# A change to a kernel

A Trainium2 kernel in raw Bass. Each change is traced through the code before it is run; then its result is given, and at the end why.

## The inputs

From the reference program:

~~~python
D_MODEL = 2048
BATCH = 1
SEQ = 256
DEPTH = 2
N_MIXERS = 2
N_MOBA = (DEPTH + 1) // 2
N_RET = DEPTH // 2
MOBA_HEAD_DIM = 128
MOBA_HEADS = D_MODEL // MOBA_HEAD_DIM
MOBA_BLOCK = 256
MOBA_TOPK = 3
MOBA_Q_CHUNK = 32
ROPE_THETA = 10000.0
RET_HEADS = max(4, D_MODEL // 256)
RET_QK_DIM = D_MODEL // RET_HEADS
RET_V_DIM = 2 * D_MODEL // RET_HEADS
RET_CHUNK = 256
GN_EPS = 1e-5
FFN_DIM = 256 * ((8 * D_MODEL // 3 + 255) // 256)
CONV_WIDTH = 3
LN_EPS = 1e-5
DEEPNORM_ALPHA = (2 * DEPTH) ** 0.25
DEEPNORM_BETA = (8 * DEPTH) ** -0.25
PAD_MULT = math.lcm(MOBA_BLOCK, RET_CHUNK, MOBA_Q_CHUNK)
kernel_name = "moba_retnet_convffn_deepnorm_hybrid"
_drawn_inputs = setup_inputs
def setup_inputs(seed: int = 0) -> dict:
    key = jax.random.key(seed)
    ks = jax.random.split(key, 14)
    D, F = D_MODEL, FFN_DIM
    nrm = lambda k, shape, scale: jax.random.normal(k, shape, jnp.float32) * scale
    return {
        "x": nrm(ks[0], (BATCH, SEQ, D), 1.0),
        "moba_wqkv": nrm(ks[1], (N_MOBA, D, 3 * D), D ** -0.5),
        "moba_wo": nrm(ks[2], (N_MOBA, D, D), D ** -0.5 * DEEPNORM_BETA),
        "ret_wq": nrm(ks[3], (N_RET, D, RET_HEADS * RET_QK_DIM), D ** -0.5),
        "ret_wk": nrm(ks[4], (N_RET, D, RET_HEADS * RET_QK_DIM), D ** -0.5),
        "ret_wv": nrm(ks[5], (N_RET, D, RET_HEADS * RET_V_DIM), D ** -0.5),
        "ret_wg": nrm(ks[6], (N_RET, D, RET_HEADS * RET_V_DIM), D ** -0.5),
        "ret_wo": nrm(ks[7], (N_RET, RET_HEADS * RET_V_DIM, D),
                      (RET_HEADS * RET_V_DIM) ** -0.5 * DEEPNORM_BETA),
        "ffn_w_in": nrm(ks[8], (DEPTH, D, 2 * F), D ** -0.5),
        "ffn_conv_w": nrm(ks[9], (DEPTH, CONV_WIDTH, 2 * F), CONV_WIDTH ** -0.5),
        "ffn_conv_b": nrm(ks[10], (DEPTH, 2 * F), 0.01),
        "ffn_w_out": nrm(ks[11], (DEPTH, F, D), F ** -0.5 * DEEPNORM_BETA),
        "ln_g": 1.0 + nrm(ks[12], (DEPTH, 2, D), 0.02),
        "ln_b": nrm(ks[13], (DEPTH, 2, D), 0.02),
    }
def setup_inputs(seed=0):
    import zlib
    import numpy as np
    out = dict(_drawn_inputs(seed))
    spreads = {}
    factors = {'ffn_conv_b': 8.0}
    for name, (base, spread) in spreads.items():
        noise = np.random.default_rng([zlib.crc32(name.encode()), seed]).standard_normal(out[name].shape)
        drawn = base * np.exp(spread * noise) if base else spread * noise
        out[name] = __import__('jax').numpy.asarray(drawn.astype(out[name].dtype))
    for name, factor in factors.items():
        out[name] = (out[name] * factor).astype(out[name].dtype)
    return out
~~~

## The kernel

This version passes the check below. Parts that the changes do not touch are left out, as marked.

~~~python
from contextlib import ExitStack
import concourse.bass as bass
import numpy as np
from concourse import mybir
F32 = mybir.dt.float32
F32R = mybir.dt.float32r
ALU = mybir.AluOpType
ACT = mybir.ActivationFunctionType
AX_X = mybir.AxisListType.X
P = 128
D = 2048
SEQ = 256
DEPTH = 2
TT = SEQ // P
KT = D // P
COLS = 512
CK = 2
CHUNK = CK * COLS
RING = 4
HEADS = D // P
GROUP = COLS // P
GROUPS = HEADS // GROUP
RHEADS = 8
RDK = D // RHEADS
F = 256 * ((8 * D // 3 + 255) // 256)
FT = F // P
FSTEPS = F // COLS
NBLK = D // COLS
ALPHA = float((2 * DEPTH) ** 0.25)
EPS = 1e-5
NEG = -3.0e38
PIECE = CK * P
PIECES = D // PIECE
NORM_ORDER = [(0, 0)] + [one for p in range(PIECES - 1) for one in ((0, p + 1), (1, p))] + [(1, PIECES - 1)]
NORMS = len(NORM_ORDER)
STORES = [(0, slice(c, c + COLS)) for c in range(0, D, COLS)] + [
    (1, slice(c, c + COLS)) for c in range(0, D - COLS, COLS)] + [
    (1, slice(c, c + PIECE)) for c in range(D - COLS, D, PIECE)]
HOLD = 2
TOKENS, FEATURES = (0, 0), (32, 48)
SLOT = CHUNK + 64
AHEAD = 4
IDLE = 18
IDLE_FIRST = 12
FIRST_DONE = [None, 1, 3, 4, 5]
XCH = KT // CK
RCH = 2 * D // P // CK
HCH = FT // CK
XQ, RQ = XCH // RING, RCH // RING
OQ = 2 * HCH // RING
Q_ATTN = 0
Q_ATTN_LOOP = Q_ATTN + XQ
Q_WO = Q_ATTN_LOOP + GROUPS * 3 * XQ - XQ
Q_FFN0 = Q_WO + NBLK * XQ
Q_OUT0 = Q_FFN0 + 2 * FSTEPS * XQ
Q_RET = Q_OUT0 + NBLK // 2 * OQ
Q_RET_LOOP = Q_RET + XQ
Q_RWO = Q_RET_LOOP + RHEADS * 3 * XQ - XQ
Q_FFN1 = Q_RWO + NBLK * RQ
Q_OUT1 = Q_FFN1 + 2 * FSTEPS * XQ
TURNS = Q_OUT1 + NBLK // 2 * OQ
N_WO = GROUPS
N_FFN0 = N_WO + NBLK // 2
N_OUT0 = N_FFN0 + FSTEPS
N_RET = N_OUT0 + NBLK // 2
N_RWO = N_RET + RHEADS
N_FFN1 = N_RWO + NBLK // 2
N_OUT1 = N_FFN1 + FSTEPS
NB_OUT0 = N_WO + NBLK // 2
NB_RET = NB_OUT0 + NBLK // 2
NB_RWO = NB_RET + RHEADS
NB_OUT1 = NB_RWO + NBLK // 2
NC_FFN0 = GROUPS
NC_RET = NC_FFN0 + FSTEPS
NC_FFN1 = NC_RET + RHEADS
NEXT_TURN = [None, Q_FFN0, Q_RET, Q_FFN1, TURNS]
B_USED = [None, NB_OUT0, NB_RET, NB_OUT1, NB_OUT1 + NBLK // 2]
PART_BEFORE = [None, 0, NORMS, 2 * NORMS, 3 * NORMS]
PIECE_ORDER = [(t, slice(p * PIECE, (p + 1) * PIECE)) for t, p in NORM_ORDER]
def build_trunk(nc, x, weights, attn_tab, causal, ident_in, ret_tab, decay_tab, conv_in, ln_g, ln_b, out):
    with ExitStack() as ctx:
        def sb(name, shape, dt=F32):
            return ctx.enter_context(nc.sbuf_tensor(name, shape, dt))
        def sem(name):
            return ctx.enter_context(nc.semaphore(name))
        h = sb("h", [P, TT, D])
        x_parts = sb("x_parts", [P, KT, 2, SEQ], F32R)
        x_hi, x_lo = x_parts[:, :, 0], x_parts[:, :, 1]
        raw = sb("raw", [P, RING, CK, COLS])
        w_hi = sb("w_hi", [P, RING, SLOT], F32R)
        w_lo = sb("w_lo", [P, RING, SLOT], F32R)
        conv_par = sb("conv_par", [P, DEPTH, 2 * FT, 4])
        ident = sb("ident", [P, P])
        idle_tile = sb("idle_tile", [P, 3 * P], F32R)
        ln_stats = sb("ln_stats", [P, TT, NBLK, 6])
        ln_mv = sb("ln_mv", [P, TT, 2])
        ln_ve = sb("ln_ve", [P, TT])
        ln_rstd = sb("ln_rstd", [P, TT])
        gn_stats = sb("gn_stats", [P, TT, 6])
        gn_mv = sb("gn_mv", [P, TT, 2])
        gn_ve = sb("gn_ve", [P, TT])
        gn_rstd = sb("gn_rstd", [P, TT])
        neg_half = sb("neg_half", [P, TT])
        eps_tile = sb("eps_tile", [P, TT])
        row_max = sb("row_max", [P, TT])
        neg_max = sb("neg_max", [P, 2, TT])
        row_sum = sb("row_sum", [P, 2, TT])
        row_inv = sb("row_inv", [P, 2, TT])
        word = 4
        sb("align", [P, 32])
        arena = sb("arena", [P, 2 * FT * SEQ])
        arena_at = nc.sbuf_base - word * 2 * FT * SEQ
        side = sb("side", [P, 2 * D])
        side_at = nc.sbuf_base - word * 2 * D
        def views(start, *parts):
            size = word * (2 * FT * SEQ if start == arena_at else 2 * D)
            got, at = [], 0
            for name, shape, dt in parts:
                got.append(nc.alloc_sbuf_tensor_at(name, shape, dt, offset=start + at))
                at += word * int(np.prod(shape[1:]))
            assert at <= size, (name, at)
            return got
        ln_gain, ln_bias = views(side_at, ("ln_gain", [P, D], F32), ("ln_bias", [P, D], F32))
        conv_u, conv_g, conv_v = views(side_at, ("conv_u", [P, 4, SEQ], F32), ("conv_g", [P, 4, SEQ], F32),
                                       ("conv_v", [P, 4, SEQ], F32))
        rot_a, rot_b, decay_sb = views(side_at, ("rot_a", [P, 4, SEQ], F32), ("rot_b", [P, 4, SEQ], F32),
                                       ("decay_sb", [P, RHEADS, SEQ], F32))
        o_hi, o_lo, q_t, k_t, v_sb, arot_a, arot_b, acos, asin, mask, probs, probs_t = views(
            arena_at, ("o_hi", [P, HEADS, SEQ], F32R), ("o_lo", [P, HEADS, SEQ], F32R),
            ("q_t", [P, GROUP, SEQ], F32), ("k_t", [P, GROUP, SEQ], F32), ("v_sb", [P, TT, COLS], F32),
            ("arot_a", [P, GROUP, SEQ], F32), ("arot_b", [P, GROUP, SEQ], F32),
            ("acos", [P, SEQ], F32), ("asin", [P, SEQ], F32), ("mask", [P, P], F32),
            ("probs", [P, 2, 3 * P], F32), ("probs_t", [P, 2, 3 * P], F32))
        hid_hi, hid_lo = views(arena_at, ("hid_hi", [P, FT, SEQ], F32R), ("hid_lo", [P, FT, SEQ], F32R))
        y_hi, y_lo, qk_r, rv_sb, gate, gy, s_t, rcos, rsin = views(
            arena_at, ("y_hi", [P, 2 * KT, SEQ], F32R), ("y_lo", [P, 2 * KT, SEQ], F32R),
            ("qk_r", [P, 2, 2, SEQ], F32), ("rv_sb", [P, TT, COLS], F32), ("gate", [P, TT, COLS], F32),
            ("gy", [P, TT, COLS], F32), ("s_t", [P, 3 * P], F32), ("rcos", [P, SEQ], F32),
            ("rsin", [P, SEQ], F32))
        acc_ab, acc_cm = [ctx.enter_context(nc.psum_tensor(n, [P, 4, COLS], F32)) for n in ("acc_ab", "acc_cm")]
        acc_a, acc_b, acc_c, mid = acc_ab[:, 0:2], acc_ab[:, 2:4], acc_cm[:, 0:2], acc_cm[:, 2:4]
        def parts(s, place):
            return [w[:, s, at:at + CHUNK].rearrange("p (k n) -> p k n", k=CK)
                    for w, at in zip((w_hi, w_lo), place)]
        def by_feature(acc):
            return acc.rearrange("p b (f n) -> p (b f) n", n=SEQ)
        def x_bank(p):
            return by_feature((mid, acc_c)[p // 2 % 2])[:, 2 * (p % 2):2 * (p % 2) + 2]
        def merged(*slots):
            out_slots = {}
            for one in slots:
                for s, steps in one.items():
                    out_slots.setdefault(s, []).extend(steps)
            return out_slots
        x_in = [sem(f"x_in{q}") for q in range(NBLK)]
        raw_in = [sem(f"raw_in{s}") for s in range(RING)]
        tables_in = sem("tables_in")
        conv_par_in = sem("conv_par_in")
        ident_in_sem = sem("ident_in_sem")
        ret_tables_in = sem("ret_tables_in")
        ln_params_in = sem("ln_params_in")
        out_stored = sem("out_stored")
        hi_ready = sem("hi_ready")
        lo_ready = sem("lo_ready")
        products = sem("products")
        first_tile = sem("first_tile")
        a_free, b_free, c_free = sem("a_free"), sem("b_free"), sem("c_free")
        x_turned, x_hi_done, x_ready = sem("x_turned"), sem("x_hi_done"), sem("x_ready")
        arot_part, arot_done = sem("arot_part"), sem("arot_done")
        scores, masked, maxed, neg_maxed = sem("scores"), sem("masked"), sem("maxed"), sem("neg_maxed")
        exps, inverted, normed = sem("exps"), sem("inverted"), sem("normed")
        p_turned, p_copied, o_done, o_hi_done, o_ready = (
            sem("p_turned"), sem("p_copied"), sem("o_done"), sem("o_hi_done"), sem("o_ready"))
        conv_copied, conv_start, conv_tap, gelu_done, gated, hid_hi_done, hid_ready = (
            sem("conv_copied"), sem("conv_start"), sem("conv_tap"), sem("gelu_done"), sem("gated"), sem("hid_hi_done"),
            sem("hid_ready"))
        summed, ln_stat, ln_mean, ln_eps, ln_scale, ln_part, ln_done = (
            sem("summed"), sem("ln_stat"), sem("ln_mean"), sem("ln_eps"), sem("ln_scale"),
            sem("ln_part"), sem("ln_done"))
        rrot_part, rrot_done, rscores, decayed, y_done, gn_stat, gn_mean, gn_eps, gn_scale, gn_done = (
            sem("rrot_part"), sem("rrot_done"), sem("rscores"), sem("decayed"), sem("y_done"),
            sem("gn_stat"), sem("gn_mean"), sem("gn_eps"), sem("gn_scale"), sem("gn_done"))
        y_gated, y_turned, y_hi_done, y_ready = (
            sem("y_gated"), sem("y_turned"), sem("y_hi_done"), sem("y_ready"))
        half_set = sem("half_set")
        idle_set = sem("idle_set")
        block = ctx.enter_context(nc.Block())
        def store(engine, i):
            t, cols = STORES[i]
            engine.wait_ge(ln_done, NORMS * 3 + i + 1)
            engine.dma_start(out[t * P:(t + 1) * P, cols], h[:, t, cols]).then_inc(out_stored, 16)
        @block.sync
        def _(sp):
            def load(s, chunk):
                sp.dma_start(raw[:, s], weights[chunk]).then_inc(raw_in[s], 16)
            def load_x(q):
                cols = slice(q * COLS, (q + 1) * COLS)
                sp.dma_start(h[:, :, cols], x[:, cols].rearrange("(t p) n -> p t n", p=P)).then_inc(x_in[q], 16)
            load_x(0)
            load(0, 0)
            load(1, 1)
            load_x(1)
            load(2, 2)
            load(3, 3)
            load_x(2)
            load_x(3)
            with sp.Fori(0, TURNS - 1) as i:
                for s in range(RING):
                    sp.wait_ge(lo_ready, RING * i + (s + 1))
                    sp.dma_start(raw[:, s], weights[bass.ds(RING * i + (RING + s), 1)].rearrange(
                        "a p k n -> p (a k) n")).then_inc(raw_in[s], 16)
            for i in range(0, len(STORES), 2):
                store(sp, i)
        @block.tensor
        def _(pe):
            def multiply_tile(acc, t, s, xh, xl, kt, first):
                o = acc[:, t]
                c = slice(t * P, (t + 1) * P)
                wh, wl = parts(s % RING, TOKENS)
                for k in range(CK):
                    pe.matmul(o, xh[:, kt + k, c], wh[:, k], start=first and k == 0, stop=False,
                              skip_group_check=True)
                    pe.matmul(o, xh[:, kt + k, c], wl[:, k], start=False, stop=False, skip_group_check=True)
                    done = pe.matmul(o, xl[:, kt + k, c], wh[:, k], start=False, stop=True,
                                     skip_group_check=True)
                return done
            def multiply(acc, turn, s, xh, xl, kt, feature_major, first):
                pe.wait_ge(lo_ready, RING * turn + (s % RING + 1))
                if feature_major:
                    wh, wl = parts(s % RING, FEATURES)
                    for k in range(CK):
                        for f in range(4):
                            o = by_feature(acc)[:, f]
                            c = slice(f * P, (f + 1) * P)
                            pe.matmul(o, wh[:, k, c], xh[:, kt + k, :], start=first and k == 0 and f % 2 == 0,
                                      stop=False, skip_group_check=True)
                            pe.matmul(o, wh[:, k, c], xl[:, kt + k, :], start=False, stop=False,
                                      skip_group_check=True)
                            last = pe.matmul(o, wl[:, k, c], xh[:, kt + k, :], start=False, stop=True,
                                             skip_group_check=True)
                else:
                    for t in range(TT):
                        last = multiply_tile(acc, t, s, xh, xl, kt, first)
                last.then_inc(products, 1)
            def product(turn, chunks, acc, free, used, xh, xl, feature_major, slots={}, ready=None, at=0,
                        hold=0):
                if free is not None:
                    pe.wait_ge(free, used)
                for s in range(chunks - hold):
                    if ready is not None:
                        pe.wait_ge(ready[0], ready[1](s))
                    multiply(acc, turn + (at + s) // RING, at + s, xh, xl, CK * s, feature_major, s == 0)
                    for step in slots.get(s, ()):
                        step()
                if hold:
                    for s in range(chunks - hold, chunks):
                        pe.wait_ge(lo_ready, RING * (turn + (at + s) // RING) + ((at + s) % RING + 1))
                        done = multiply_tile(acc, 0, at + s, xh, xl, CK * s, False)
                    done.then_inc(first_tile, 1)
                    for s in range(chunks - hold, chunks):
                        multiply_tile(acc, 1, at + s, xh, xl, CK * s, False).then_inc(products, 1)
            def x_tiles(stage):
                return (x_ready, lambda s: PIECES * stage + s + 1)
            def wide_multiply(acc, turn, s):
                pe.wait_ge(lo_ready, RING * turn + (s % RING + 1))
                wh, wl = parts(s % RING, FEATURES)
                for k in range(CK):
                    for f in range(4):
                        c = slice(f * P, (f + 1) * P)
                        pe.matmul(acc[:, f], wh[:, k, c],
                                  x_parts[:, CK * s + k].rearrange("p a n -> p (a n)"),
                                  start=s == 0 and k == 0, stop=False, skip_group_check=True)
                        last = pe.matmul(acc[:, f, SEQ:2 * SEQ], wl[:, k, c], x_hi[:, CK * s + k, :],
                                         start=False, stop=True, skip_group_check=True)
                last.then_inc(products, 1)
            def wide_product(turn, acc, free, used, slots={}, ready=None):
                pe.wait_ge(free, used)
                for s in range(XCH):
                    if ready is not None:
                        pe.wait_ge(ready[0], ready[1](s))
                    wide_multiply(acc, turn + s // RING, s)
                    for step in slots.get(s, ()):
                        step()
            def turn_piece(stage, p):
                if stage == 0:
                    pe.wait_ge(x_in[p * PIECE // COLS], 16)
                else:
                    pe.wait_ge(ln_done, NORMS * (stage - 1) + NORM_ORDER.index((1, p)) + 1)
                if p >= 4:
                    pe.wait_ge(x_ready, PIECES * stage + p - 3)
                for f in range(CK):
                    for t in range(TT):
                        last = pe.transpose(x_bank(p)[:, f, t * P:(t + 1) * P],
                                            h[:, t, p * PIECE + f * P:p * PIECE + (f + 1) * P], ident[:])
                last.then_inc(x_turned, 1)
            def idle_matmuls(count):
                for _ in range(count):
                    pe.matmul(mid[:, 1, 0:3 * P], idle_tile[:, 0:P], idle_tile[:], start=True, stop=True,
                              skip_group_check=True)
            def first_product(stage, turn, used, wide=False):
                if stage == 0:
                    pe.wait_ge(idle_set, 1)
                    idle_matmuls(IDLE_FIRST)
                    pe.wait_ge(ident_in_sem, 16)
                else:
                    idle_matmuls(IDLE)
                turn_piece(stage, 0)
                turn_piece(stage, 1)
                slots = {s: [lambda p=s + 2: turn_piece(stage, p)] for s in range(PIECES - 2)}
                if wide:
                    wide_product(turn, acc_ab, a_free, used, slots, x_tiles(stage))
                else:
                    product(turn, XCH, acc_a, None if used == 0 else a_free, used, x_hi, x_lo, True, slots,
                            x_tiles(stage))
            def head_scores(g, i):
                pe.wait_ge(arot_done, 2 * g + 2)
                pe.matmul(mid[:, 0, 0:P], q_t[:, i, 0:P], k_t[:, i, 0:P], start=True, stop=True)
                pe.matmul(mid[:, 0, P:3 * P], q_t[:, i, P:SEQ], k_t[:, i, :], start=True,
                          stop=True).then_inc(scores, 1)
            def head_turn(g, i, free=None, count=None):
                hd = GROUP * g + i
                pe.wait_ge(normed, TT * hd + TT)
                if free is not None:
                    pe.wait_ge(free, count)
                for c in range(3):
                    last = pe.transpose(mid[:, 1, c * P:(c + 1) * P], probs[:, i % 2, c * P:(c + 1) * P], ident[:])
                last.then_inc(p_turned, 1)
            def head_values(g, i, free, count):
                hd = GROUP * g + i
                pe.wait_ge(p_copied, hd + 1)
                pe.wait_ge(c_free, g + 1)
                pe.wait_ge(free, count)
                c = slice(i * P, (i + 1) * P)
                pe.matmul(mid[:, 1, 0:SEQ], v_sb[:, 0, c], probs_t[:, i % 2, 0:SEQ], start=True, stop=False,
                          skip_group_check=True)
                pe.matmul(mid[:, 1, P:SEQ], v_sb[:, 1, c], probs_t[:, i % 2, SEQ:3 * P], start=False, stop=True,
                          skip_group_check=True).then_inc(o_done, 1)
            def group(g):
                turn = Q_ATTN_LOOP + 3 * XQ * g
                product(turn, XCH, acc_b, None, None, x_hi, x_lo, True)
                product(turn + XQ, XCH, acc_c, None, None, x_hi, x_lo, False, {
                    3: [lambda: head_scores(g, 0)],
                    5: [lambda: head_turn(g, 0), lambda: head_scores(g, 1)],
                    7: [lambda: head_turn(g, 1, p_copied, GROUP * g + 1), lambda: head_scores(g, 2)]})
                return {0: [lambda: head_values(g, 0, p_copied, GROUP * g + 2)],
                        1: [lambda: head_values(g, 1, o_ready, GROUP * g + 1)],
                        2: [lambda: head_turn(g, 2, o_ready, GROUP * g + 2), lambda: head_scores(g, 3)],
                        3: [lambda: head_values(g, 2, p_copied, GROUP * g + 3)],
                        5: [lambda: head_turn(g, 3, o_ready, GROUP * g + 3)],
                        6: [lambda: head_values(g, 3, p_copied, GROUP * g + 4)]}
            first_product(0, Q_ATTN, 0)
            with pe.Fori(0, GROUPS - 1) as g:
                tail = group(g)
                product(Q_ATTN_LOOP + 2 * XQ + 3 * XQ * g, XCH, acc_a, a_free, g + 1, x_hi, x_lo, True, tail)
            tail = group(GROUPS - 1)
            product(Q_WO, XCH, acc_a, a_free, N_WO, o_hi, o_lo, False, tail, (o_ready, lambda s: 2 * s + 2))
            for n in range(1, NBLK):
                product(Q_WO + n * XQ, XCH, (acc_a, acc_b)[n % 2], (a_free, b_free)[n % 2], N_WO + n // 2,
                        o_hi, o_lo, False, hold=HOLD if n == NBLK - 1 else 0)
            def ffn(layer, q_in, n_in, nc_in, q_out, n_out, nb_out, last):
                stage = 2 * layer + 1
                first_product(stage, q_in, n_in, wide=True)
                with pe.Fori(0, FSTEPS - 1) as i:
                    turn = q_in + XQ + 2 * XQ * i
                    wide_product(turn, acc_cm, c_free, nc_in + i)
                    wide_product(turn + XQ, acc_ab, a_free, n_in + 1 + i)
                wide_product(q_out - XQ, acc_cm, c_free, nc_in + FSTEPS - 1)
                hidden = (hid_ready, lambda s: FSTEPS * layer + s // 2 + 1)
                if not last:
                    with pe.Fori(0, NBLK // 2) as i:
                        turn = q_out + OQ * i
                        product(turn, HCH, acc_a, a_free, n_out + i, hid_hi, hid_lo, False, ready=hidden)
                        product(turn, HCH, acc_b, b_free, nb_out + i, hid_hi, hid_lo, False, at=HCH,
                                hold=HOLD)
                else:
                    product(q_out, HCH, acc_a, a_free, n_out, hid_hi, hid_lo, False, ready=hidden)
                    product(q_out, HCH, acc_b, b_free, nb_out, hid_hi, hid_lo, False, at=HCH)
                    product(q_out + OQ, HCH, acc_a, a_free, n_out + 1, hid_hi, hid_lo, False)
                    product(q_out + OQ, HCH, acc_b, b_free, nb_out + 1, hid_hi, hid_lo, False, at=HCH, hold=RING)
            ffn(0, Q_FFN0, N_FFN0, NC_FFN0, Q_OUT0, N_OUT0, NB_OUT0, False)
            def retention_scores(hd):
                pe.wait_ge(rrot_done, 2 * hd + 2)
                for m in range(TT):
                    for d in range(2):
                        last = pe.matmul(mid[:, 0, m * SEQ:SEQ + m * P], qk_r[:, 1, d, m * P:(m + 1) * P],
                                         qk_r[:, 0, d, m * P:SEQ], start=d == 0, stop=d == 1,
                                         skip_group_check=True)
                last.then_inc(rscores, 1)
            def retention_values(hd):
                pe.wait_ge(decayed, TT * hd + TT)
                pe.wait_ge(b_free, NB_RET + hd + 1)
                pe.matmul(mid[:, 1, :], s_t[:, 0:P], rv_sb[:, 0, :], start=True, stop=True)
                pe.matmul(mid[:, 0, :], s_t[:, P:SEQ], rv_sb[:, 0, :], start=True, stop=False)
                pe.matmul(mid[:, 0, :], s_t[:, SEQ:3 * P], rv_sb[:, 1, :], start=False,
                          stop=True).then_inc(y_done, 1)
            def retention_turn(hd):
                pe.wait_ge(y_gated, hd + 1)
                o = by_feature(mid)
                for f in range(4):
                    for t in range(TT):
                        last = pe.transpose(o[:, f, t * P:(t + 1) * P], gy[:, t, f * P:(f + 1) * P], ident[:])
                last.then_inc(y_turned, 1)
            def retention_head(hd):
                turn = Q_RET_LOOP + 3 * XQ * hd
                product(turn, XCH, acc_b, b_free, NB_RET + hd, x_hi, x_lo, False, {
                    3: [lambda: retention_scores(hd)]})
                product(turn + XQ, XCH, acc_c, c_free, NC_RET + hd, x_hi, x_lo, False, {
                    0: [lambda: retention_values(hd)]})
                return {1: [lambda: retention_turn(hd)]}
            first_product(2, Q_RET, N_RET)
            with pe.Fori(0, RHEADS - 1) as hd:
                tail = retention_head(hd)
                product(Q_RET_LOOP + 2 * XQ + 3 * XQ * hd, XCH, acc_a, a_free, N_RET + 1 + hd,
                        x_hi, x_lo, True, tail)
            tail = retention_head(RHEADS - 1)
            product(Q_RWO, RCH, acc_a, a_free, N_RWO, y_hi, y_lo, False, tail, (y_ready, lambda s: s // 2 + 1))
            for n in range(1, NBLK):
                product(Q_RWO + n * RQ, RCH, (acc_a, acc_b)[n % 2], (a_free, b_free)[n % 2],
                        (N_RWO, NB_RWO)[n % 2] + n // 2,
                        y_hi, y_lo, False, hold=HOLD if n == NBLK - 1 else 0)
            ffn(1, Q_FFN1, N_FFN1, NC_FFN1, Q_OUT1, N_OUT1, NB_OUT1, True)
        @block.scalar
        def _(act):
            def copy(o, i):
                return act.activation(o, i, ACT.Copy)
            def round_chunk(turn, s, place):
                act.wait_ge(raw_in[s], 16 * turn + 16)
                copy(parts(s, place)[0], raw[:, s]).then_inc(hi_ready, 1)
            def stream(turn, chunks, slots={}, behind={}, place=TOKENS, then=TOKENS):
                for s in range(chunks):
                    act.wait_ge(products, RING * (turn + s // RING) + (s % RING + 1))
                    for step in slots.get(s, ()):
                        step()
                    round_chunk(turn + s // RING + 1, s % RING, place if s + RING < chunks else then)
                    for step in behind.get(s, ()):
                        step()
            def load_ln_params(stage):
                act.dma_start(ln_gain[:], ln_g[stage - 1].partition_broadcast(P)).then_inc(ln_params_in, 16)
                act.dma_start(ln_bias[:], ln_b[stage - 1].partition_broadcast(P)).then_inc(ln_params_in, 16)
            def round_x(stage, p):
                act.wait_ge(x_turned, PIECES * stage + p + 1)
                copy(x_hi[:, CK * p:CK * p + CK], x_bank(p)).then_inc(x_hi_done, 1)
            def x_slots(stage):
                return {s: [lambda p=AHEAD + s: round_x(stage, p)] for s in range(PIECES - AHEAD)}
            act.dma_start(ident[:], ident_in).then_inc(ident_in_sem, 16)
            for p in range(AHEAD):
                round_x(0, p)
                if p < RING:
                    round_chunk(0, p, FEATURES)
            def head_exp(g, i):
                hd = GROUP * g + i
                act.wait_ge(neg_maxed, hd + 1)
                for t, c in ((0, slice(0, P)), (1, slice(P, 3 * P))):
                    act.activation(probs[:, i % 2, c], mid[:, 0, c], ACT.Exp, scale=float(P) ** -0.5,
                                   bias=neg_max[:, i % 2, t:t + 1],
                                   accum_out=row_sum[:, i % 2, t:t + 1]).then_inc(exps, 1)
            def head_copy(g, i):
                act.wait_ge(p_turned, GROUP * g + i + 1)
                copy(probs_t[:, i % 2], mid[:, 1, 0:3 * P]).then_inc(p_copied, 1)
            def values_copy(dst, acc, free):
                copy(dst[:], acc).then_inc(free, 1)
            def head_round(g, i):
                hd = GROUP * g + i
                act.wait_ge(o_done, hd + 1)
                copy(o_hi[:, bass.ds(hd, 1), :], mid[:, 1:2, 0:SEQ]).then_inc(o_hi_done, 1)
            def group(g, then):
                turn = Q_ATTN_LOOP + 3 * XQ * g
                stream(turn, XCH, place=FEATURES, then=TOKENS)
                stream(turn + XQ, XCH, then=then, slots={
                    3: [lambda: head_exp(g, 0)],
                    5: [lambda: head_copy(g, 0), lambda: head_exp(g, 1)],
                    7: [lambda: values_copy(v_sb, acc_c, c_free), lambda: head_copy(g, 1),
                        lambda: head_exp(g, 2)]})
                return {0: [lambda: head_round(g, 0)],
                        1: [lambda: head_round(g, 1)],
                        2: [lambda: head_copy(g, 2), lambda: head_exp(g, 3)],
                        3: [lambda: head_round(g, 2)],
                        5: [lambda: head_copy(g, 3)],
                        6: [lambda: head_round(g, 3)]}
            def load_tables():
                act.dma_start(acos[:], attn_tab[0]).then_inc(tables_in, 16)
                act.dma_start(asin[:], attn_tab[1]).then_inc(tables_in, 16)
                act.dma_start(mask[:], causal).then_inc(tables_in, 16)
            stream(Q_ATTN, XCH, behind=merged(x_slots(0), {1: [load_tables]}), place=FEATURES, then=FEATURES)
            with act.Fori(0, GROUPS - 1) as g:
                tail = group(g, FEATURES)
                stream(Q_ATTN_LOOP + 2 * XQ + 3 * XQ * g, XCH, tail, place=FEATURES, then=FEATURES)
            tail = group(GROUPS - 1, TOKENS)
            stream(Q_WO, XCH, tail)
            load_ln_params(1)
            act.dma_start(conv_par[:], conv_in).then_inc(conv_par_in, 16)
            for n in range(1, NBLK):
                stream(Q_WO + n * XQ, XCH, then=FEATURES if n == NBLK - 1 else TOKENS)
            def conv_first_part(acc):
                copy(conv_u[:], acc[:, :, 0:SEQ]).then_inc(conv_copied, 1)
            def conv_last_tap(layer, feature, free, used, dst):
                act.wait_ge(free, used + 1)
                for f in range(4):
                    par = conv_par[:, layer, bass.ds(feature + f, 1), :]
                    act.activation(dst[:, f], conv_u[:, f], ACT.Identity,
                                   bias=par[:, :, 0:1].rearrange("p a b -> p (a b)"),
                                   scale=par[:, :, 3:4].rearrange("p a b -> p (a b)")).then_inc(conv_start, 1)
            def ffn(layer, q_in, n_in, nc_in, q_out, last):
                for p in range(AHEAD):
                    round_x(2 * layer + 1, p)
                if layer == 0:
                    act.wait_ge(conv_par_in, 16)
                def gate_start(i):
                    conv_last_tap(layer, 4 * i, a_free, n_in + i, conv_g)
                def gelu(i):
                    act.wait_ge(conv_tap, 16 * (FSTEPS * layer + i) + 8)
                    act.activation(conv_g[:], conv_g[:], ACT.Gelu_apprx_tanh).then_inc(gelu_done, 1)
                def value_start(i):
                    conv_last_tap(layer, FT + 4 * i, c_free, nc_in + i, conv_v)
                def round_hidden(i):
                    act.wait_ge(gated, FSTEPS * layer + i + 1)
                    copy(hid_hi[:, bass.ds(4 * i, 4), :], conv_v[:]).then_inc(hid_hi_done, 1)
                def value_block(i):
                    return {0: [lambda: gate_start(i)], 2: [lambda: gelu(i)],
                            XCH - 1: [lambda: conv_first_part(acc_cm)]}
                def behind_value(i):
                    return {0: [lambda: value_start(i)], 2: [lambda: round_hidden(i)]}
# ... lines 523 to 530 left out
                def load_behind_hidden():
                    act.wait_ge(hid_ready, FSTEPS * (layer + 1))
                    load_ln_params(2 * layer + 2)
# ... lines 534 to 540 left out
            def load_ret_tables():
                act.dma_start(rcos[:], ret_tab[0]).then_inc(ret_tables_in, 16)
                act.dma_start(rsin[:], ret_tab[1]).then_inc(ret_tables_in, 16)
                act.dma_start(decay_sb[:], decay_tab.rearrange("h p n -> p h n")).then_inc(ret_tables_in, 16)
            def make_gate():
                act.activation(gate[:], acc_c, ACT.Silu).then_inc(c_free, 1)
            def round_y(hd):
                act.wait_ge(y_turned, hd + 1)
                copy(y_hi[:, bass.ds(4 * hd, 4), :], by_feature(mid)).then_inc(y_hi_done, 1)
            def retention_head(hd, then):
                turn = Q_RET_LOOP + 3 * XQ * hd
                stream(turn, XCH, {XCH - 1: [lambda: values_copy(rv_sb, acc_b, b_free)]})
                stream(turn + XQ, XCH, {XCH - 1: [make_gate]}, then=then)
                return {1: [lambda: round_y(hd)]}
# ... lines 555 to 568 left out
        def _(pool):
            def ln_rsqrt(n):
                for t in range(TT):
                    pool.wait_ge(ln_mean, TT * n + t + 1)
                    pool.tensor_tensor(ln_ve[:, t:t + 1], ln_mv[:, t, 1:2], eps_tile[:, t:t + 1],
                                       ALU.add).then_inc(ln_eps, 1)
                    pool.wait_ge(ln_eps, TT * n + t + 1)
                    pool.tensor_tensor(ln_rstd[:, t:t + 1], ln_ve[:, t:t + 1], neg_half[:, t:t + 1],
                                       ALU.pow).then_inc(ln_scale, 1)
            pool.memset(idle_tile[:].bitcast(F32), 0.0).then_inc(idle_set, 1)
            pool.memset(neg_half[:], -0.5).then_inc(half_set, 1)
            pool.memset(eps_tile[:], EPS).then_inc(half_set, 1)
# ... lines 581 to 591 left out
        def _(dve):
            def split_chunk(turn, s, place):
                dve.wait_ge(hi_ready, RING * turn + (s + 1))
                wh, wl = parts(s, place)
                dve.tensor_tensor(wl, raw[:, s], wh.bitcast(F32), ALU.subtract).then_inc(lo_ready, 1)
            def stream(turn, chunks, slots={}, at=0, behind={}, place=TOKENS, then=TOKENS, last=None):
                for s in range(chunks):
                    dve.wait_ge(products, RING * (turn + (at + s) // RING) + ((at + s) % RING + 1))
                    for step in slots.get(s, ()):
                        step()
                    split_chunk(turn + (at + s) // RING + 1, (at + s) % RING,
                                place if s + RING < (last or chunks) else then)
                    for step in behind.get(s, ()):
                        step()
            def low_x(stage, p):
                dve.wait_ge(x_hi_done, PIECES * stage + p + 1)
                c = slice(CK * p, CK * p + CK)
                dve.tensor_tensor(x_lo[:, c], x_bank(p), x_hi[:, c].bitcast(F32),
                                  ALU.subtract).then_inc(x_ready, 1)
# ... lines 611 to 614 left out
            def rotate(occ, acc, free, used, dst):
                if isinstance(occ, int) and occ == 0:
                    dve.wait_ge(tables_in, 48)
                p4 = by_feature(acc)
                cb = acos[:].unsqueeze(1).broadcast_to([P, GROUP, SEQ])
                sb_ = asin[:].unsqueeze(1).broadcast_to([P, GROUP, SEQ])
                dve.tensor_tensor(arot_a[:], p4, cb, ALU.mult).then_inc(arot_part, 1)
                dve.tensor_tensor(arot_b[0:64], p4[64:128], sb_[64:128], ALU.mult).then_inc(arot_part, 1)
                dve.tensor_tensor(arot_b[64:128], p4[0:64], sb_[0:64], ALU.mult).then_inc(free, 1)
                dve.wait_ge(arot_part, 2 * occ + 2)
                dve.wait_ge(free, used + 1)
                dve.tensor_tensor(dst[:], arot_a[:], arot_b[:], ALU.add).then_inc(arot_done, 1)
            def head_max(g, i):
                hd = GROUP * g + i
                dve.wait_ge(scores, hd + 1)
                both = mid[:, 0].rearrange("p (a n) -> p a n", n=SEQ)[:, :, 0:P]
                dve.tensor_tensor(both, both, mask[:].unsqueeze(1).broadcast_to([P, 2, P]),
                                  ALU.add).then_inc(masked, 1)
                dve.wait_ge(masked, hd + 1)
                dve.tensor_reduce(row_max[:, 0:1], mid[:, 0, 0:P], AX_X, ALU.max).then_inc(maxed, 1)
                dve.tensor_reduce(row_max[:, 1:2], mid[:, 0, P:3 * P], AX_X, ALU.max).then_inc(maxed, 1)
                dve.wait_ge(maxed, TT * hd + TT)
                dve.tensor_scalar(neg_max[:, i % 2], row_max[:], -float(P) ** -0.5, None,
                                  ALU.mult).then_inc(neg_maxed, 1)
            def head_norm(g, i):
                hd = GROUP * g + i
                dve.wait_ge(exps, TT * hd + TT)
                dve.reciprocal(row_inv[:, i % 2], row_sum[:, i % 2]).then_inc(inverted, 1)
                dve.wait_ge(inverted, hd + 1)
                for t, c in ((0, slice(0, P)), (1, slice(P, 3 * P))):
                    dve.tensor_scalar(probs[:, i % 2, c], probs[:, i % 2, c], row_inv[:, i % 2, t:t + 1], None,
                                      ALU.mult).then_inc(normed, 1)
            def head_low(g, i):
                hd = GROUP * g + i
                dve.wait_ge(o_hi_done, hd + 1)
                dve.tensor_tensor(o_lo[:, bass.ds(hd, 1), :], mid[:, 1:2, 0:SEQ],
                                  o_hi[:, bass.ds(hd, 1), :].bitcast(F32), ALU.subtract).then_inc(o_ready, 1)
            def group(g, then):
                turn = Q_ATTN_LOOP + 3 * XQ * g
                stream(turn, XCH, {
                    XCH - 1: [lambda: rotate(2 * g + 1, acc_b, b_free, g, k_t)]}, place=FEATURES, then=TOKENS)
                stream(turn + XQ, XCH, then=then, slots={
                    3: [lambda: head_max(g, 0)],
# ... lines 658 to 666 left out
            def residual(stage, n, acc, free, used):
                occ = NBLK * (stage - 1) + n
                for t, (signal) in ((0, summed), (1, free)):
                    c = h[:, t, bass.ds(COLS * n, COLS)]
                    dve.scalar_tensor_tensor(out=c, in0=c, scalar=ALPHA, in1=acc[:, t], op0=ALU.mult,
                                             op1=ALU.add).then_inc(signal, 1)
                dve.wait_ge(summed, occ + 1)
                dve.wait_ge(free, used + 1)
                for t in range(TT):
                    dve.bn_stats(ln_stats[:, t, bass.ds(n, 1), :].rearrange("p a s -> p (a s)"),
                                 h[:, t, bass.ds(COLS * n, COLS)]).then_inc(ln_stat, 1)
            def last_residual(stage, t, done, count, wait=True):
                c = slice(D - COLS, D)
                dve.wait_ge(done, count)
                dve.scalar_tensor_tensor(out=h[:, t, c], in0=h[:, t, c], scalar=ALPHA, in1=acc_b[:, t],
                                         op0=ALU.mult, op1=ALU.add).then_inc(b_free if t else summed, 1)
                if t == 0:
# ... lines 684 to 691 left out
            def center(stage, i, t, c):
                dve.scalar_tensor_tensor(out=h[:, t, c], in0=h[:, t, c], scalar=ln_mv[:, t, 0:1],
                                         in1=ln_gain[:, c], op0=ALU.subtract, op1=ALU.mult).then_inc(ln_part, 1)
            def scale_shift(stage, i, t, c):
                dve.wait_ge(ln_part, PART_BEFORE[stage] + i + 1)
                if c.start == 0:
                    dve.wait_ge(ln_scale, TT * (stage - 1) + t + 1)
                dve.scalar_tensor_tensor(out=h[:, t, c], in0=h[:, t, c], scalar=ln_rstd[:, t:t + 1],
                                         in1=ln_bias[:, c], op0=ALU.mult, op1=ALU.add).then_inc(ln_done, 1)
            def norm_step(stage, i, order):
                if i + 1 < len(order):
                    center(stage, i + 1, *order[i + 1])
                scale_shift(stage, i, *order[i])
            def norm_piece(stage, p):
                first = NORM_ORDER.index((1, p - 1)) + 1
                for i in range(first, NORM_ORDER.index((1, p)) + 1):
                    norm_step(stage, i, PIECE_ORDER)
# ... lines 709 to 725 left out
            def last_layer_norm(stage):
                dve.wait_ge(ln_params_in, 32 * stage)
                last_residual(stage, 0, first_tile, FIRST_DONE[stage])
                center(stage, 0, *STORES[0])
                for i in range(len(STORES)):
                    if i == 2:
                        last_residual(stage, 1, products, RING * NEXT_TURN[stage])
                    norm_step(stage, i, STORES)
            def x_slots(stage):
                if stage == 0:
                    return {s: [lambda p=AHEAD + s: low_x(stage, p)] for s in range(PIECES - AHEAD)}
                def piece(p):
                    if p + 1 < PIECES:
                        norm_piece(stage, p + 1)
                    low_x(stage, p)
                return {s: [lambda p=AHEAD + s: piece(p)] for s in range(PIECES - AHEAD)}
# ... lines 742 to 750 left out
            for n in range(1, NBLK - 1):
                stream(Q_WO + n * XQ, XCH, {XCH - 1: [
                    lambda: residual(1, n, (acc_a, acc_b)[n % 2], (a_free, b_free)[n % 2], N_WO + n // 2)]})
            stream(Q_FFN0 - XQ, XCH - HOLD, last=XCH, then=FEATURES)
            layer_norm(1)
            def conv_sum(acc, occ, free):
                dve.wait_ge(conv_copied, occ + 1)
                dve.tensor_tensor(conv_u[:], acc[:, :, SEQ:2 * SEQ], conv_u[:], ALU.add).then_inc(free, 1)
            def conv_taps(layer, occ, feature, dst):
                for column, shift in ((2, 1), (1, 2)):
                    for f in range(4):
                        par = conv_par[:, layer, bass.ds(feature + f, 1), column:column + 1]
                        if shift == 1:
                            dve.wait_ge(conv_start, 4 * occ + f + 1)
                        else:
                            dve.wait_ge(conv_tap, 8 * occ + f + 1)
                        dve.scalar_tensor_tensor(out=dst[:, f, shift:SEQ], in0=conv_u[:, f, 0:SEQ - shift],
                                                 scalar=par.rearrange("p a b -> p (a b)"), in1=dst[:, f, shift:SEQ],
                                                 op0=ALU.mult, op1=ALU.add).then_inc(conv_tap, 1)
            def ffn(layer, q_in, n_in, nc_in, q_out, n_out, nb_out, last):
                def gate_taps(i):
                    conv_taps(layer, 2 * (FSTEPS * layer + i), 4 * i, conv_g)
                def value_taps(i):
                    n = FSTEPS * layer + i
                    conv_taps(layer, 2 * n + 1, FT + 4 * i, conv_v)
                    dve.wait_ge(conv_tap, 16 * n + 16)
                    dve.wait_ge(gelu_done, n + 1)
                    dve.tensor_tensor(conv_v[:], conv_v[:], conv_g[:], ALU.mult).then_inc(gated, 1)
                def low_hidden(i):
                    n = FSTEPS * layer + i
                    dve.wait_ge(hid_hi_done, n + 1)
                    c = bass.ds(4 * i, 4)
                    dve.tensor_tensor(hid_lo[:, c, :], conv_v[:], hid_hi[:, c, :].bitcast(F32),
                                      ALU.subtract).then_inc(hid_ready, 1)
                def gate_sum(i):
                    return {XCH - 1: [lambda: conv_sum(acc_ab, 2 * (FSTEPS * layer + i), a_free)]}
                def value_block(i):
                    return {1: [lambda: gate_taps(i)],
                            XCH - 1: [lambda: conv_sum(acc_cm, 2 * (FSTEPS * layer + i) + 1, c_free)]}
                def behind_value(i):
                    return {1: [lambda: value_taps(i)], 3: [lambda: low_hidden(i)]}
# ... lines 792 to 798 left out
                for i in range(NBLK // 2):
# ... lines 800 to 802 left out
                    if i < NBLK // 2 - 1:
                        stream(turn, HCH, {HCH - 1: [
                            lambda: residual(stage, 2 * i + 1, acc_b, b_free, nb_out + i)]}, at=HCH)
                    else:
                        stream(turn, HCH - (RING if last else HOLD), at=HCH, last=HCH, then=TOKENS if last else FEATURES)
# ... lines 808 to 826 left out
            def decay_scores(hd):
                dve.wait_ge(rscores, hd + 1)
                for c in (slice(0, SEQ), slice(SEQ, 3 * P)):
                    width = c.stop - c.start
                    dve.scalar_tensor_tensor(
                        out=s_t[:, c], in0=mid[:, 0, c], scalar=float(RDK) ** -0.5,
                        in1=decay_sb[:, bass.ds(hd, 1), 0:width].rearrange("p a n -> p (a n)"),
                        op0=ALU.mult, op1=ALU.mult).then_inc(decayed, 1)
            def group_stats(hd):
                dve.wait_ge(y_done, hd + 1)
                for t in range(TT):
                    dve.bn_stats(gn_stats[:, t], mid[:, 1 - t, :]).then_inc(gn_stat, 1)
                dve.wait_ge(gn_stat, TT * hd + TT)
            def group_mean(hd):
                for t in range(TT):
                    dve.bn_aggr(gn_mv[:, t], gn_stats[:, t]).then_inc(gn_mean, 1)
            def group_norm(hd):
                dve.wait_ge(gn_scale, hd + 1)
                for t in range(TT):
                    dve.tensor_scalar(gy[:, t], mid[:, 1 - t, :], gn_mv[:, t, 0:1], gn_rstd[:, t:t + 1],
                                      ALU.subtract, ALU.mult).then_inc(gn_done, 1)
            def gate_y(hd):
                dve.wait_ge(gn_done, TT * hd + TT)
                dve.wait_ge(c_free, NC_RET + hd + 1)
                dve.tensor_tensor(gy[:], gy[:], gate[:], ALU.mult).then_inc(y_gated, 1)
            def low_y(hd):
                dve.wait_ge(y_hi_done, hd + 1)
                c = bass.ds(4 * hd, 4)
                dve.tensor_tensor(y_lo[:, c, :], by_feature(mid), y_hi[:, c, :].bitcast(F32),
                                  ALU.subtract).then_inc(y_ready, 1)
            def retention_head(hd, then):
                turn = Q_RET_LOOP + 3 * XQ * hd
                stream(turn, XCH, {3: [lambda: decay_scores(hd)]})
                stream(turn + XQ, XCH, {0: [lambda: group_stats(hd)], 2: [lambda: group_norm(hd)],
                                        XCH - 1: [lambda: gate_y(hd)]},
                       behind={0: [lambda: group_mean(hd)]}, then=then)
                return {1: [lambda: low_y(hd)]}
# ... lines 864 to 871 left out
            for n in range(1, NBLK - 1):
                stream(Q_RWO + n * RQ, RCH, {RCH - 1: [
                    lambda: residual(3, n, (acc_a, acc_b)[n % 2], (a_free, b_free)[n % 2],
                                     (N_RWO, NB_RWO)[n % 2] + n // 2)]})
            stream(Q_FFN1 - RQ, RCH - HOLD, last=RCH, then=FEATURES)
            layer_norm(3)
            ffn(1, Q_FFN1, N_FFN1, NC_FFN1, Q_OUT1, N_OUT1, NB_OUT1, True)
def column_blocks(w):
    rows, cols = w.shape
    return w.reshape(rows // (CK * P), CK, P, cols // COLS, COLS).transpose(3, 0, 2, 1, 4)
# ... lines 882 to 887 left out
    def ffn(layer):
        w_in = column_blocks(inp["ffn_w_in"][layer])
        got = []
        for i in range(FSTEPS):
            got += [w_in[i], w_in[FSTEPS + i]]
        return got + list(column_blocks(inp["ffn_w_out"][layer]))
# ... lines 894 to 902 left out
def rope_table(dim):
    inv = np.float32(10000.0) ** (-np.arange(0, dim, 2, dtype=np.float32) / np.float32(dim))
    ang = np.arange(SEQ, dtype=np.float32)[None, :] * inv.astype(np.float32)[:, None]
    return np.cos(ang).astype(np.float32), np.sin(ang).astype(np.float32)
def constants():
    cos, sin = rope_table(P)
    attn = np.stack([np.concatenate([cos, cos]), np.concatenate([sin, -sin])])
    ret = np.stack(rope_table(RDK))
    causal = np.where(np.arange(P)[None, :] <= np.arange(P)[:, None], 0.0, NEG).astype(np.float32)
    log_gamma = np.log1p(-np.exp2(-5.0 - np.arange(RHEADS, dtype=np.float64)))
    ahead = np.arange(SEQ)[None, :] - np.arange(P)[:, None]
    decay = np.where(ahead >= 0, np.exp(np.maximum(ahead, 0)[None] * log_gamma[:, None, None]), 0.0)
    return {"attn_tab": attn, "causal": causal, "ident_in": np.eye(P, dtype=np.float32),
            "ret_tab": ret, "decay_tab": decay.astype(np.float32)}
def kernel(**inputs):
# ... lines 918 to 930 left out
    args = {n: nc.dram_tensor(f"in_{n}_dram", a.shape, mybir.dt.from_np(a.dtype), kind="ExternalInput").ap()
            for n, a in arrays.items()}
    out = nc.dram_tensor("out_0_dram", (SEQ, D), F32, kind="ExternalOutput").ap()
# ... lines 934 to 937 left out
~~~

## The check

Each version is built for the chip and then run in the instruction-level simulator with its race detector on. The run must end, and the outputs must be finite and agree with the reference within bounds. A version can fail by a data race, a semaphore race, a deadlock, NaN or inf, wrong values, a read of memory that it has not written, or a refusal by the build. The simulator fills memory that was never written with NaN and refuses most reads of bytes that still belong to an earlier tile.

## Change 1, to the kernel above

~~~diff
--- before.py
+++ after.py
@@ -42,6 +42,7 @@
 AHEAD = 4
 IDLE = 18
 IDLE_FIRST = 12
+IDLE_SECOND = 6
 FIRST_DONE = [None, 1, 3, 4, 5]
 XCH = KT // CK
 RCH = 2 * D // P // CK
@@ -306,6 +307,8 @@
                     idle_matmuls(IDLE)
                 turn_piece(stage, 0)
                 turn_piece(stage, 1)
+                if stage == 0:
+                    idle_matmuls(IDLE_SECOND)
                 slots = {s: [lambda p=s + 2: turn_piece(stage, p)] for s in range(PIECES - 2)}
                 if wide:
                     wide_product(turn, acc_ab, a_free, used, slots, x_tiles(stage))
~~~

### Trace

1. Hunk 1 adds the constant `IDLE_SECOND = 6`. Hunk 2, in `first_product` on the tensor queue, adds `if stage == 0: idle_matmuls(IDLE_SECOND)` between `turn_piece(stage, 1)` and the building of `slots`. It touches `mid[:, 1, 0:3 * P]` in PSUM and reads `idle_tile`. No semaphore is added, and no semaphore count changes.

2. Operands of the new matmuls. `idle_tile` is `[P, 3 * P]` F32R. It is zeroed by `pool.memset(idle_tile[:].bitcast(F32), 0.0).then_inc(idle_set, 1)`, and the tensor queue has passed `pe.wait_ge(idle_set, 1)` at the top of the stage 0 branch. The output is 384 fp32 columns, 1536 bytes of a 2048-byte bank, so it stays in one bank. The operands are legal and written beforehand. The name `IDLE_SECOND` is defined at module level before use.

3. Which bank is it? `acc_cm` is `[P, 4, COLS]`, four banks, and `mid = acc_cm[:, 2:4]`. So `mid[:, 1]` is the fourth bank of `acc_cm`. The call is `pe.matmul(mid[:, 1, 0:3 * P], ..., start=True, stop=True, ...)`, and with zero operands it overwrites columns 0 to 383 of that bank with 0.

4. Where do the transposes go? `x_bank(p)` is `by_feature((mid, acc_c)[p // 2 % 2])[:, 2 * (p % 2):2 * (p % 2) + 2]`, with `by_feature` splitting each 512-column bank in two features of 256.
   - p = 0: `mid`, features 0 and 1, which is `mid` bank 0.
   - p = 1: `mid`, features 2 and 3, which is `mid` bank 1, columns 0 to 511.
   - p = 2, 3: the two banks of `acc_c`.
   - p = 5: `mid` bank 1 again, after `pe.wait_ge(x_ready, 2)` at stage 0.

   So `turn_piece(0, 1)` fills all of `mid` bank 1, and the new matmuls write 384 of its 512 columns directly behind it.

5. Are piece 1's readers finished by then? `turn_piece(0, 1)` ends with `last.then_inc(x_turned, 1)`, taking `x_turned` to 2. ScalarE's `round_x(0, 1)` waits `act.wait_ge(x_turned, PIECES * stage + p + 1)`, that is 2, then does `copy(x_hi[:, CK * p:CK * p + CK], x_bank(p))`. VectorE's `low_x` waits `x_hi_done` at 2 and reads `x_bank(1)` once more, then increments `x_ready`. `x_ready` at 2 shows that both reads are over. The tensor queue meets no wait between the transpose and the first new matmul. Its next `x_ready` wait is in the product, `ready[1](0)`, which is 1, and that stands after the new matmuls.

6. Could ScalarE be guaranteed to read first or last? Its read may begin as soon as `x_turned` reaches 2, while the matmuls are already next on the tensor queue; nothing makes them wait. Nothing delays ScalarE past them either, and if it were delayed it would read zeros. The Trainium skill's PSUM page says two engines on one bank and quadrant at once raise a collision and need a semaphore guard; here there is none. This suspicion leads to a failure.

7. Why do the older uses hold? `idle_matmuls(IDLE_FIRST)` and `idle_matmuls(IDLE)` come before `turn_piece(stage, 0)`. At stage 0, nothing else has used `mid` before the first 12; piece 1's transposes follow on the same queue, and the same skill says matmuls complete in program order. The new call sits on the other side of the transposes, where the bank holds live data.

8. Effect on values, if unchecked: columns 0 to 255 of the bank are the first feature of piece 1 and 256 to 383 the first token tile of the second. Zeros there would feed `x_hi` and `x_lo` for k tiles 2 and 3, hence finite wrong projections.

9. Remaining places. Stages 1 to 3 do not take the new branch. `products`, `x_turned` and `x_ready` counts are unchanged, so no deadlock appears. The left-out lines include the VectorE part that starts stage 0, yet no line there can put a wait on the tensor queue, whose block is printed whole.

10. Ranking: the unordered write of `mid` bank 1 against the ScalarE copy and VectorE subtract of piece 1 exists on every schedule and arises at the start of the run. Wrong values would appear only at the output comparison. With the race detector on, a data race is expected first.

Verdict before the run: it fails with a data race (chance of passing: 3 in 100).

### Result

The version failed with a data race.

~~~text
PsumBankConflict: PSUM bank conflict (core 0): Activation READ(acc_cm) and the earlier PE WRITE(acc_cm) both use PSUM bank 7, partitions 0-31, and nothing orders them: the earlier instruction is PE instruction #26 and engine Activation is only synchronized with PE instructions through #20.
Prior Instruction I-179 :  PE Matmult out=[dt.float32@acc_cm_set+1536:[[2048, 128], [1, 384]]] in=[dt.float32r@idle_tile_set:[[384, 128], [1, 384]], dt.float32r@idle_tile_set:[[384, 128], [1, 128]]] start_tensor_calc=True stop_tensor_calc=True tile_size=(128, 128) tile_position=(0, 0) 
Current Instruction I-7028 : ACT Activation wait:S[x_turned]>=2 out=[dt.float32r@x_parts_set+1024:[[8192, 128], [512, 2], [1, 256]]] in=[dt.float32@acc_cm_set+1536:[[2048, 128], [1, 512]], 0, 1, 0] func=ActivationFunctionType.Copy  update:S[x_hi_done]++1
~~~

## Trying a fix

Steps 4 and 5 found it. The Activation READ, waiting x_turned >= 2, is ordered through PE #20 (12 idle matmuls plus eight transposes); #26 is the sixth new matmul, on bank 7. The idle output can leave the transpose banks; `acc_b` has no reader until its own product.

~~~diff
--- before.py
+++ after.py
@@ -295,7 +295,7 @@
                                             h[:, t, p * PIECE + f * P:p * PIECE + (f + 1) * P], ident[:])
                 last.then_inc(x_turned, 1)
-            def idle_matmuls(count):
+            def idle_matmuls(count, acc=mid):
                 for _ in range(count):
-                    pe.matmul(mid[:, 1, 0:3 * P], idle_tile[:, 0:P], idle_tile[:], start=True, stop=True,
+                    pe.matmul(acc[:, 1, 0:3 * P], idle_tile[:, 0:P], idle_tile[:], start=True, stop=True,
                               skip_group_check=True)
             def first_product(stage, turn, used, wide=False):
@@ -309,5 +309,5 @@
                 turn_piece(stage, 1)
                 if stage == 0:
-                    idle_matmuls(IDLE_SECOND)
+                    idle_matmuls(IDLE_SECOND, acc_b)
                 slots = {s: [lambda p=s + 2: turn_piece(stage, p)] for s in range(PIECES - 2)}
                 if wide:
~~~

The six matmuls now write bank 1 of `acc_b`, which no engine reads before `group(0)` multiplies into it. That product starts each bank with `start=True` at f = 0 and f = 2, so the zeros and written-bits left behind are replaced. Its readers wait on `products`, ordered after both. No count or allocation changes. The small remaining risk is a left-out line that touches `acc_b` early. Chance of passing: 96 in 100.

The patched version passed the check.

The patched version passes, so the overlap with the Activation read is gone; it was not run on a chip. The patch cures the fault by moving the output and adds no wait. It keeps all six matmuls where the change put them and gives up nothing. That nothing touches `acc_b` earlier rests partly on left-out VectorE lines, as the forecast allows.

## Why change 1 failed

The rule: accesses by two engines to one bank and quadrant have to be ordered, and the Trainium skill's PSUM page states it. Before the change, every write of the bank ahead of the copy came before the signal that the copy waits on. A chip is harmed too: by that page overlapping accesses raise `PSUM_COLLISION`, and a later copy would get zeros in 384 of its 512 columns (not run).

The trace in hindsight. The verdict was right. Steps 4 and 5 decided it, and they hold. The result settles the pair as the ScalarE copy; the VectorE subtract in `low_x` is likely exposed too but is not named.

One slip: step 6 says "Nothing delays ScalarE past them either", which is too strong. It passes over `round_chunk(0, 0, FEATURES)`, which waits on `raw_in[0]` ahead of `round_x(0, 1)` and may delay the copy past the new matmuls without ordering the two.

The second effect, wrong values from the overwritten columns, is absent from the patched version, whose outputs agree with the reference. The VectorE half of steps 5 and 10 leans on left-out lines: the call of `low_x` for pieces 0 to 3 of stage 0 is not printed.

To carry over. When filler matmuls are moved or added on the tensor queue, check whether their PSUM bank holds data that another engine has been signalled to read, and whether the filler comes after that signal with no wait on the reader.
